# Admission limits for the concurrent memory and attention head tasks, and slot counts of their scratch tiles, in a manually scheduled mLSTM/attention block

A Trainium2 kernel in Tile, reviewed for correctness before it was run.

## The reference

~~~python
import jax, jax.numpy as jnp
from jax import lax
import numpy as np
D_MODEL = 2048
BATCH = 1
SEQ = 256
DEPTH = 1
PLE_DIM = 256
M_HEADS = 4
M_QK_DIM = 128
M_V_DIM = 256
M_CONV = 4
M_CHUNK = 64
F_BIAS_LO = 3.0
F_BIAS_HI = 6.0
A_HEADS = 8
A_HEAD_DIM = 128
MOBA_BLOCK = 256
MOBA_TOPK = 3
A_QCHUNK = 16
ROPE_THETA = 500000.0
ROPE_DIM = A_HEAD_DIM // 4
D_FF = 4 * D_MODEL
EPS = 1e-6
M_QK_W = M_HEADS * M_QK_DIM
M_V_W = M_HEADS * M_V_DIM
A_W = A_HEADS * A_HEAD_DIM
SPLITS = (M_QK_W, M_QK_W, M_V_W, M_V_W, M_HEADS, M_HEADS, A_W, A_W, A_W, D_MODEL, D_MODEL)
IN_WIDTH = M_QK_W * 2 + M_V_W * 2 + M_HEADS * 2 + A_W * 3 + D_MODEL * 2
kernel_name = 'hybrid_mlstm_moba_block'
def rmsnorm(x, g):
    x32 = x.astype(jnp.float32)
    y = x32 * lax.rsqrt(jnp.mean(x32 * x32, axis=-1, keepdims=True) + EPS)
    return (y * g.astype(jnp.float32)).astype(x.dtype)
def to_heads(t, n):
    b, s, _ = t.shape
    return t.reshape(b, s, n, -1).transpose(0, 2, 1, 3)
def causal_dwconv(x, w, b):
    y = lax.conv_general_dilated(
        x, w[:, None, :].astype(x.dtype), window_strides=(1,), padding=[(M_CONV - 1, 0)],
        dimension_numbers=('NWC', 'WIO', 'NWC'), feature_group_count=x.shape[-1])
    return y + b.astype(x.dtype)
def partial_rope(x, positions):
    half = ROPE_DIM // 2
    inv_freq = ROPE_THETA ** (-jnp.arange(half, dtype=jnp.float32) * 2.0 / ROPE_DIM)
    ang = positions.astype(jnp.float32)[:, None, :, None] * inv_freq
    cos, sin = jnp.cos(ang), jnp.sin(ang)
    xr = x[..., :ROPE_DIM].astype(jnp.float32)
    x1, x2 = xr[..., :half], xr[..., half:]
    rot = jnp.concatenate([x1 * cos - x2 * sin, x2 * cos + x1 * sin], axis=-1).astype(x.dtype)
    return jnp.concatenate([rot, x[..., ROPE_DIM:]], axis=-1)
def mlstm_chunkwise(q, k, v, i_pre, f_pre):
    B, H, S, dk = q.shape
    dv = v.shape[-1]
    L = M_CHUNK
    N = S // L
    qc = q.reshape(B, H, N, L, dk)
    kc = k.reshape(B, H, N, L, dk)
    vc = v.reshape(B, H, N, L, dv)
    ig = i_pre.reshape(B, H, N, L)
    bcum = jnp.cumsum(jax.nn.log_sigmoid(f_pre).reshape(B, H, N, L), axis=-1)
    def step(carry, xs):
        C, n, m = carry
        q_, k_, v_, ig_, b_ = xs
        qC = jnp.einsum('bhld,bhdv->bhlv', q_, C)
        qn = jnp.einsum('bhld,bhd->bhl', q_, n)
        g = b_[..., -1]
        a = g[..., None] - b_ + ig_
        m_new = jnp.maximum(g + m, jnp.max(a, axis=-1))
        w = jnp.exp(a - m_new[..., None])
        decay = jnp.exp(g + m - m_new)
        C = decay[..., None, None] * C + jnp.einsum('bhl,bhld,bhlv->bhdv', w, k_, v_)
        n = decay[..., None] * n + jnp.einsum('bhl,bhld->bhd', w, k_)
        return (C, n, m_new), (qC, qn, m)
    xs = (jnp.moveaxis(qc, 2, 0), jnp.moveaxis(kc, 2, 0), jnp.moveaxis(vc, 2, 0),
          jnp.moveaxis(ig, 2, 0), jnp.moveaxis(bcum, 2, 0))
    init = (jnp.zeros((B, H, dk, dv), jnp.float32), jnp.zeros((B, H, dk), jnp.float32),
            jnp.zeros((B, H), jnp.float32))
    _, (qC, qn, m_prev) = lax.scan(step, init, xs)
    qC = jnp.moveaxis(qC, 0, 2)
    qn = jnp.moveaxis(qn, 0, 2)
    m_prev = jnp.moveaxis(m_prev, 0, 2)
    causal = jnp.tril(jnp.ones((L, L), dtype=bool))
    dmat = jnp.where(causal, bcum[..., :, None] - bcum[..., None, :] + ig[..., None, :], -jnp.inf)
    inter = bcum + m_prev[..., None]
    m_t = jnp.maximum(inter, jnp.max(dmat, axis=-1))
    s = jnp.einsum('bhntd,bhnsd->bhnts', qc, kc) * jnp.exp(dmat - m_t[..., None])
    e_inter = jnp.exp(inter - m_t)
    num = e_inter[..., None] * qC + jnp.einsum('bhnts,bhnsv->bhntv', s, vc)
    den = e_inter * qn + jnp.sum(s, axis=-1)
    h = num / jnp.maximum(jnp.abs(den), jnp.exp(-m_t))[..., None]
    return h.reshape(B, H, S, dv)
def head_rmsnorm(h, g):
    B, H, S, dv = h.shape
    y = h * lax.rsqrt(jnp.mean(h * h, axis=-1, keepdims=True) + EPS)
    y = y * g.astype(jnp.float32).reshape(H, dv)[None, :, None, :]
    return y.transpose(0, 2, 1, 3).reshape(B, S, H * dv)
def moba_attention(q, k, v):
    B, H, S, Dh = q.shape
    BLK = MOBA_BLOCK
    NB = -(-S // BLK)
    S_pad = NB * BLK
    pad = ((0, 0), (0, 0), (0, S_pad - S), (0, 0))
    kb = jnp.pad(k, pad).reshape(B, H, NB, BLK, Dh)
    vb = jnp.pad(v, pad).reshape(B, H, NB, BLK, Dh)
    k_mean = jnp.mean(kb.astype(jnp.float32), axis=3)
    scores = jnp.einsum('bhsd,bhnd->bhsn', q.astype(jnp.float32), k_mean)
    q_blk = jnp.arange(S) // BLK
    fully_past = jnp.arange(NB)[None, :] < q_blk[:, None]
    scores = jnp.where(fully_past, scores, -jnp.inf)
    K_SEL = min(MOBA_TOPK, NB)
    _, idx = lax.top_k(scores, K_SEL)
    QC = A_QCHUNK
    Nq = S // QC
    q_ch = jnp.moveaxis(q.reshape(B, H, Nq, QC, Dh), 2, 0)
    idx_ch = jnp.moveaxis(idx.reshape(B, H, Nq, QC, K_SEL), 2, 0)
    starts = jnp.arange(Nq, dtype=jnp.int32) * QC
    bi = jnp.arange(B)[:, None, None, None]
    hi = jnp.arange(H)[None, :, None, None]
    scale = Dh ** -0.5
    def one_chunk(args):
        q_c, idx_c, start = args
        c = start // BLK
        k_sel = kb[bi, hi, idx_c]
        v_sel = vb[bi, hi, idx_c]
        k_own = lax.dynamic_index_in_dim(kb, c, axis=2, keepdims=False)
        v_own = lax.dynamic_index_in_dim(vb, c, axis=2, keepdims=False)
        lp = jnp.einsum('bhqd,bhqjld->bhqjl', q_c, k_sel).astype(jnp.float32) * scale
        lp = jnp.where((jnp.arange(K_SEL) < c)[:, None], lp, -jnp.inf)
        lo = jnp.einsum('bhqd,bhld->bhql', q_c, k_own).astype(jnp.float32) * scale
        q_pos = start + jnp.arange(QC)
        k_pos = c * BLK + jnp.arange(BLK)
        lo = jnp.where(k_pos[None, :] <= q_pos[:, None], lo, -jnp.inf)
        logits = jnp.concatenate([lp.reshape(B, H, QC, K_SEL * BLK), lo], axis=-1)
        w = jax.nn.softmax(logits, axis=-1).astype(v.dtype)
        wp = w[..., :K_SEL * BLK].reshape(B, H, QC, K_SEL, BLK)
        wo = w[..., K_SEL * BLK:]
        return (jnp.einsum('bhqjl,bhqjld->bhqd', wp, v_sel)
                + jnp.einsum('bhql,bhld->bhqd', wo, v_own))
    out = lax.map(one_chunk, (q_ch, idx_ch, starts))
    return jnp.moveaxis(out, 0, 2).reshape(B, H, S, Dh)
def setup_inputs(seed: int = 0) -> dict:
    key = jax.random.key(seed)
    ks = jax.random.split(key, 24)
    def nrm(k, shape, scale):
        return jax.random.normal(k, shape, jnp.float32) * scale
    def gain(k, shape):
        return 1.0 + 0.02 * jax.random.normal(k, shape, jnp.float32)
    f_bias = jnp.linspace(F_BIAS_LO, F_BIAS_HI, M_HEADS, dtype=jnp.float32)
    b_if = jnp.stack([0.1 * jax.random.normal(ks[4], (DEPTH, M_HEADS), jnp.float32),
                      f_bias[None, :] + 0.1 * jax.random.normal(ks[5], (DEPTH, M_HEADS), jnp.float32)],
                     axis=1)
    return {
        'x': nrm(ks[0], (BATCH, SEQ, D_MODEL), 1.0),
        'p': nrm(ks[1], (DEPTH, BATCH, SEQ, PLE_DIM), 1.0),
        'positions': jnp.broadcast_to(jnp.arange(SEQ, dtype=jnp.int32), (BATCH, SEQ)),
        'attn_norm': gain(ks[2], (DEPTH, D_MODEL)),
        'w_in': nrm(ks[3], (DEPTH, D_MODEL, IN_WIDTH), D_MODEL ** -0.5),
        'b_if': b_if,
        'conv_w': nrm(ks[6], (DEPTH, M_CONV, 2 * M_QK_W), M_CONV ** -0.5),
        'conv_b': nrm(ks[7], (DEPTH, 2 * M_QK_W), 0.01),
        'm_out_norm': gain(ks[8], (DEPTH, M_V_W)),
        'w_up_m': nrm(ks[9], (DEPTH, M_V_W, D_MODEL), M_V_W ** -0.5),
        'w_up_a': nrm(ks[10], (DEPTH, A_W, D_MODEL), A_W ** -0.5),
        'w_out': nrm(ks[11], (DEPTH, D_MODEL, D_MODEL), D_MODEL ** -0.5),
        'mlp_norm': gain(ks[12], (DEPTH, D_MODEL)),
        'w_ff1': nrm(ks[13], (DEPTH, D_MODEL, D_FF), D_MODEL ** -0.5),
        'w_ff2': nrm(ks[14], (DEPTH, D_FF, D_MODEL), D_FF ** -0.5),
        'ple_norm': gain(ks[15], (DEPTH, D_MODEL)),
        'w_ple_gate': nrm(ks[16], (DEPTH, D_MODEL, D_MODEL), D_MODEL ** -0.5),
        'w_ple_proj': nrm(ks[17], (DEPTH, PLE_DIM, D_MODEL), PLE_DIM ** -0.5),
        'final_norm': gain(ks[18], (D_MODEL,)),
    }
def reference(x, p, positions, attn_norm, w_in, b_if, conv_w, conv_b, m_out_norm, w_up_m, w_up_a,
              w_out, mlp_norm, w_ff1, w_ff2, ple_norm, w_ple_gate, w_ple_proj, final_norm):
    offs = np.cumsum(np.array(SPLITS))[:-1].tolist()
    for i in range(DEPTH):
        h = rmsnorm(x, attn_norm[i])
        z = h @ w_in[i]
        mq, mk, mv, mo, mi, mf, aq, ak, av, gm, ga = jnp.split(z, offs, axis=-1)
        qk = jax.nn.silu(causal_dwconv(jnp.concatenate([mq, mk], axis=-1), conv_w[i], conv_b[i]))
        mq, mk = qk[..., :M_QK_W], qk[..., M_QK_W:]
        i_pre = (mi.astype(jnp.float32) + b_if[i, 0].astype(jnp.float32)).transpose(0, 2, 1)
        f_pre = (mf.astype(jnp.float32) + b_if[i, 1].astype(jnp.float32)).transpose(0, 2, 1)
        hm = mlstm_chunkwise(to_heads(mq, M_HEADS).astype(jnp.float32),
                             to_heads(mk, M_HEADS).astype(jnp.float32) * (M_QK_DIM ** -0.5),
                             to_heads(mv, M_HEADS).astype(jnp.float32), i_pre, f_pre)
        hm = head_rmsnorm(hm, m_out_norm[i]).astype(x.dtype) * jax.nn.sigmoid(mo)
        qa = partial_rope(to_heads(aq, A_HEADS), positions)
        ka = partial_rope(to_heads(ak, A_HEADS), positions)
        va = to_heads(av, A_HEADS)
        ha = moba_attention(qa, ka, va)
        ha = ha.transpose(0, 2, 1, 3).reshape(x.shape[0], x.shape[1], A_W)
        merged = (jax.nn.sigmoid(gm) * (hm @ w_up_m[i])
                  + jax.nn.sigmoid(ga) * (ha @ w_up_a[i]))
        x = x + merged @ w_out[i]
        h = rmsnorm(x, mlp_norm[i])
        x = x + jnp.square(jax.nn.relu(h @ w_ff1[i])) @ w_ff2[i]
        h = rmsnorm(x, ple_norm[i])
        x = x + jax.nn.sigmoid(h @ w_ple_gate[i]) * (p[i] @ w_ple_proj[i])
    return rmsnorm(x, final_norm)
_first_inputs = setup_inputs
def setup_inputs(seed=0):
    import zlib
    import numpy as np
    out = dict(_first_inputs(seed))
    spreads = {}
    factors = {'attn_norm': 5.1,
     'conv_b': 8.0,
     'm_out_norm': 8.0,
     'mlp_norm': 3.45,
     'ple_norm': 8.0,
     'final_norm': 2.838}
    for name, (base, spread) in spreads.items():
        noise = np.random.default_rng([zlib.crc32(name.encode()), seed]).standard_normal(out[name].shape)
        drawn = base * np.exp(spread * noise) if base else spread * noise
        out[name] = __import__('jax').numpy.asarray(drawn.astype(out[name].dtype))
    for name, factor in factors.items():
        out[name] = (out[name] * factor).astype(out[name].dtype)
    return out
_drawn_inputs = setup_inputs
def setup_inputs(seed=0):
    import zlib
    import numpy as np
    out = dict(_drawn_inputs(seed))
    spreads = {}
    factors = {'conv_b': 8.0,
     'm_out_norm': 10.387,
     'ple_norm': 200.0,
     'final_norm': 22.939,
     'mlp_norm': 3.35,
     'p': 8.0,
     'w_ple_gate': 8.0,
     'w_ple_proj': 8.0}
    for name, (base, spread) in spreads.items():
        noise = np.random.default_rng([zlib.crc32(name.encode()), seed]).standard_normal(out[name].shape)
        drawn = base * np.exp(spread * noise) if base else spread * noise
        out[name] = __import__('jax').numpy.asarray(drawn.astype(out[name].dtype))
    for name, factor in factors.items():
        out[name] = (out[name] * factor).astype(out[name].dtype)
    return out
~~~

## The kernel before

This version deadlocked:

~~~text
DeadlockException: Deadlock detected!
Tile wst_2478 (needed by I-2479, InstDMACopy from kernel.py::186) is waiting for a slot of tag 'wst' (without tag= or offset=, a tile's tag is its name) of pool 'stage' (bufs=4); all of that tag's slots are held by wst_2357, wst_2384, wst_2407, wst_2438.
Tile as_2468 (needed by I-2469, InstTensorTensor from kernel.py::110) is waiting for a slot of tag 'as' (without tag= or offset=, a tile's tag is its name) of pool 'tmp' (bufs=2); all of that tag's slots are held by as_2456, as_2462.
If the tiles on a line above must be live at the same time, raise bufs= for their tag or give some of them another tag.
  line 764, in kernel: with _tile.TileContext(nc) as tc:
~~~

~~~python
from contextlib import ExitStack
import numpy as np
import concourse.bass as bass
import concourse.tile as tile
from concourse import mybir
F32 = mybir.dt.float32
F32R = mybir.dt.float32r
I32 = mybir.dt.int32
AF = mybir.ActivationFunctionType
OP = mybir.AluOpType
AX = mybir.AxisListType
D = 2048
T = 256
FF = 8192
EPS = 1e-6
NEG = -3.0e38
MH, MQK, MV = 4, 128, 256
AH, DH = 8, 128
SCALE = 128 ** -0.5
OFF = dict(mq=0, mk=512, mv=1024, mo=2048, mi=3072, mf=3076, aq=3080, ak=4104, av=5128,
           gm=6152, ga=8200)
LOOK = 3
STAGE = 4
STEP = 2.62
C_G1, C_G2, C_G3, C_G4, C_CW, C_CB, C_MN, C_BIF = 0, 16, 32, 48, 64, 96, 104, 112
NCOL = 113
K_ID, K_CA, K_CB, K_FR, K_SG, NCON = 0, 128, 384, 768, 769, 770
def plan():
    g = []
    for n in range(2):
        g.append(("av", n))
    g += [("mq", 0), ("mk", 0), ("gate", 0), ("mv", 0), ("mv", 1), ("mo", 0), ("mo", 1)]
    for n in range(2):
        g += [("aq", n), ("ak", n)]
    for n in range(4):
        g += [("gm", n), ("um", n)]
    for n in range(4):
        g += [("ga", n), ("ua", n)]
    for n in range(4):
        g.append(("wo", n))
    for j in range(4):
        g += [("f1", 4 * j + n) for n in range(4)] + [("f2", 4 * j + n) for n in range(4)]
    for n in range(4):
        g += [("pg", n), ("pp", n)]
    return g
def pack_weights(w_in, w_up_m, w_up_a, w_out, w_ff1, w_ff2, w_pg, w_pp):
    def cut(w):
        k, n = w.shape
        per = 1024 // n
        return w.reshape(k // (128 * per), per, 128, n).transpose(0, 2, 1, 3).reshape(-1, 128, 1024)
    out = []
    for name, n in plan():
        c = slice(512 * n, 512 * n + 512)
        if name == "gate":
            w = np.zeros((D, 128), np.float32)
            w[:, 0:4] = w_in[:, OFF["mi"]:OFF["mi"] + 4]
            w[:, 32:36] = w_in[:, OFF["mf"]:OFF["mf"] + 4]
        elif name in OFF:
            o = OFF[name] + 512 * n
            w = w_in[:, o:o + 512]
        elif name == "um":
            w = w_up_m[:, c]
        elif name == "ua":
            w = w_up_a[:, c]
        elif name == "wo":
            w = w_out[:, c]
        elif name == "f1":
            w = w_ff1[:, c]
        elif name == "f2":
            j, m = divmod(n, 4)
            w = w_ff2[2048 * j:2048 * j + 2048, 512 * m:512 * m + 512]
        elif name == "pg":
            w = w_pg[:, c]
        else:
            w = w_pp[:, c]
        out.append(cut(w))
    return np.concatenate(out)
class Block:
    def __init__(self, ctx, tc, aps):
        self.tc, self.nc, self.d = tc, tc.nc, aps
        E = ctx.enter_context
        self.cp = E(tc.tile_pool(name="const", bufs=1))
        self.sp = E(tc.tile_pool(name="stage", bufs=STAGE))
        self.wp = E(tc.tile_pool(name="w", bufs=LOOK + 1))
        self.bp = E(tc.tile_pool(name="blk", bufs=36))
        self.gp = E(tc.tile_pool(name="g4", bufs=11))
        self.tp = E(tc.tile_pool(name="tmp", bufs=2))
        self.pd = E(tc.tile_pool(name="pd", bufs=5, space=bass.MemoryType.PSUM))
        self.ps = E(tc.tile_pool(name="ps", bufs=3, space=bass.MemoryType.PSUM))
        self.at = self.vt = 0.0
        self.now = 0
        self.tasks = []
        self.done = set()
        self.open = 0
        self.forced = []
    @staticmethod
    def n(ap):
        r = 1
        for s in ap.shape[1:]:
            r *= s
        return r
    def act(self, out, in_, func, **kw):
        self.at += (self.n(out) + 112) / 1200
        self.nc.scalar.activation(out, in_, func, **kw)
    def copy(self, out, in_):
        self.at += (self.n(out) + 112) / 1200
        self.nc.scalar.copy(out, in_)
    def tt(self, out, a, b, op):
        self.vt += (self.n(out) + 66) / 960
        self.nc.vector.tensor_tensor(out, a, b, op=op)
    def ts(self, out, a, s1, s2, op0, op1=None):
        self.vt += (self.n(out) + 66) / 960
        if op1 is None:
            self.nc.vector.tensor_scalar(out, a, s1, None, op0)
        else:
            self.nc.vector.tensor_scalar(out, a, s1, s2, op0, op1)
    def stt(self, out, a, s, b, op0, op1):
        self.vt += (self.n(out) + 66) / 960
        self.nc.vector.scalar_tensor_tensor(out, a, s, b, op0, op1)
    def recip(self, out, in_):
        self.vt += (8 * self.n(out) + 66) / 960
        self.nc.vector.reciprocal(out, in_)
    def mm(self, out, lhsT, rhs, start=True, stop=True):
        self.nc.tensor.matmul(out, lhsT=lhsT, rhs=rhs, start=start, stop=stop)
    def spawn(self, gen, front=False):
        t = [gen, 0]
        if front:
            self.tasks.insert(0, t)
        else:
            self.tasks.append(t)
    def advance(self, t):
        try:
            w = next(t[0])
            t[1] = self.now + (w or 0)
        except StopIteration:
            self.tasks.remove(t)
    def side(self):
        lim = (self.now + 1) * STEP + 0.4
        self.at = max(self.at, self.now * STEP)
        self.vt = max(self.vt, self.now * STEP)
        moved = True
        while moved:
            moved = False
            for t in list(self.tasks):
                if t[1] > self.now:
                    continue
                if max(self.at, self.vt) >= lim:
                    return
                self.advance(t)
                moved = True
    def force(self, what):
        self.forced.append((self.now, what))
        before = len(self.tasks)
        assert before, what
        for t in list(self.tasks):
            if t in self.tasks:
                t[1] = self.now
                self.advance(t)
    def wait(self, *keys):
        while not all(k in self.done for k in keys):
            yield 1
    def bank(self):
        while self.open >= 3:
            yield 1
        self.open += 1
        return self.ps.tile([128, 512], F32, name="side")
    def free(self):
        self.open -= 1
    def split(self, blk, src, gain=None):
        if gain is None:
            self.copy(blk[:, 0:T], src)
            self.tt(blk[:, T:], src, blk[:, 0:T].bitcast(F32), OP.subtract)
        else:
            self.act(blk[:, 0:T], src, AF.Copy, scale=gain)
            self.stt(blk[:, T:], src, gain, blk[:, 0:T].bitcast(F32), OP.mult, OP.subtract)
    def blk(self):
        return self.bp.tile([128, 512], F32R, name="blk")
    def dma(self, i):
        if i >= self.nchunk:
            return
        t = self.sp.tile([128, 1024], F32, name="wst")
        self.stage[i] = t
        parts = 2 if i == 0 else 1
        for a in range(parts):
            c = slice(1024 // parts * a, 1024 // parts * (a + 1))
            self.nc.sync.dma_start(out=t[:, c], in_=self.d["w"][i][:, c])
    def prep(self, i):
        if i >= self.nchunk:
            return
        s = self.stage.pop(i)
        h = self.wp.tile([128, 1024], F32R, name="wh")
        l = self.wp.tile([128, 1024], F32R, name="wl")
        parts = 2 if i == 0 else 1
        for a in range(parts):
            c = slice(1024 // parts * a, 1024 // parts * (a + 1))
            self.copy(h[:, c], s[:, c])
            self.tt(l[:, c], s[:, c], h[:, c].bitcast(F32), OP.subtract)
        self.w[i] = (h, l)
        self.dma(i + STAGE)
    def load_x(self, q, parts=1):
        t = self.new4()
        self.x[q] = t
        n = 4 // parts
        for a in range(parts):
            c = slice(n * a, n * a + n)
            self.nc.sync.dma_start(out=t[:, c], in_=self.d["x"][:, 4 * q + n * a:4 * q + n * a + n])
    def xt(self, k):
        return self.x[k // 4][:, k % 4]
    def square_in(self, key, src, first):
        sq = self.tp.tile([128, T], F32, name="sq", bufs=2)
        self.act(sq, src, AF.Square)
        if first:
            self.acc[key] = self.tp.tile([128, T], F32, name="nacc", bufs=1)
            self.nc.vector.tensor_copy(self.acc[key], sq)
            self.vt += 0.2
        else:
            self.tt(self.acc[key], self.acc[key], sq, OP.add)
    def rsqrt(self, y, v):
        s = self.tp.tile(list(v.shape), F32, name="rs_s")
        self.act(s, v, AF.Sqrt)
        self.recip(y, s)
        self.tt(s, y, y, OP.mult)
        self.tt(s, s, v, OP.mult)
        self.ts(s, s, -0.5, 1.5, OP.mult, OP.add)
        self.tt(y, y, s, OP.mult)
    def spread(self, out, col):
        rd = self.tp.tile([128, 2, 128], F32, name="rd", bufs=2)
        for b in range(2):
            self.ts(rd[:, b], self.ident, col[:, b:b + 1], None, OP.mult)
        return rd
    def stats(self, key, gap=1):
        ps = yield from self.bank()
        for b in range(2):
            self.mm(ps[:, b:b + 1], self.acc[key][:, 128 * b:128 * b + 128], self.ones[:, 0:1])
        if gap:
            yield gap
        v = self.tp.tile([128, 2], F32, name="st_v")
        self.ts(v, ps[:, 0:2], 1.0 / D, EPS, OP.mult, OP.add)
        y = self.cp.tile([128, 2], F32, name=f"r{key}")
        self.rsqrt(y, v)
        self.rcol[key] = y
        rd = self.spread(None, y)
        if gap:
            yield gap
        self.mm(ps[:, 256:512], self.ones, rd.rearrange("p b t -> p (b t)"))
        if gap:
            yield gap
        rb = self.tp.tile([128, T], F32, name="rb")
        self.copy(rb, ps[:, 256:512])
        self.free()
        self.rb[key] = rb
        self.done.add(f"rb{key}")
    def by_token(self, g4, key):
        self.tt(g4, g4, self.rb[key][:, None, :].broadcast_to([128, 4, T]), OP.mult)
    def gather(self, dst, ps):
        lo = self.tp.tile([128, T], F32, name="lo", bufs=4)
        self.copy(lo, ps[:, T:512])
        self.tt(dst, ps[:, 0:T], lo, OP.add)
    def new4(self):
        return self.gp.tile([128, 4, T], F32, name="g4")
    def evac(self, name, n, ps):
        if name in ("av", "mv"):
            for b in range(2):
                t = self.bp.tile([128, 512], F32, name="blk")
                self.act(t, ps[b], AF.Copy, scale=self.rcol[1][:, b:b + 1])
                self.val[name, n, b] = t
            self.done.add(f"{name}{n}")
        elif name == "gate":
            g = self.tp.tile([128, T], F32, name="gates", bufs=1)[0:36]
            lo = self.tp.tile([128, T], F32, name="lo", bufs=4)
            self.copy(lo[0:36], ps[0][0:36, T:512])
            self.tt(g, ps[0][0:36, 0:T], lo[0:36], OP.add)
            self.spawn(self.gates(g), front=True)
        elif name in ("mq", "mk", "mo", "aq", "ak", "gm", "ga"):
            g4 = self.new4()
            for m in range(4):
                self.gather(g4[:, m], ps[m])
            self.val[name, n] = g4
            self.spawn({"mq": self.conv, "mk": self.conv, "aq": self.rope, "ak": self.rope,
                        "mo": self.sigm, "gm": self.sigm, "ga": self.sigm}[name](name, n))
        elif name in ("um", "ua"):
            g4 = self.new4()
            for m in range(4):
                self.gather(g4[:, m], ps[m])
            self.spawn((self.merge_m if name == "um" else self.merge_a)(n, g4), front=True)
        elif name in ("wo", "f2"):
            last = name == "wo" or n >= 12
            key, gain = (2, C_G2) if name == "wo" else (3, C_G3)
            g = n % 4
            for m in range(4):
                x = self.xt(4 * g + m)
                self.tt(x, x, ps[m][:, 0:T], OP.add)
                self.tt(x, x, ps[m][:, T:512], OP.add)
            if last:
                self.spawn(self.next_operand(key, gain, g), front=True)
        elif name == "f1":
            g4 = self.new4()
            for m in range(4):
                self.gather(g4[:, m], ps[m])
            self.spawn(self.hidden(n, g4), front=True)
        elif name == "pg":
            g4 = self.new4()
            for m in range(4):
                self.gather(g4[:, m], ps[m])
            self.by_token(g4, 3)
            self.act(g4, g4, AF.Sigmoid)
            self.val[name, n] = g4
        elif name == "pp":
            g4 = self.val.pop(("pg", n))
            for m in range(4):
                pp = self.tp.tile([128, T], F32, name="hmt", bufs=2)
                self.gather(pp, ps[m])
                x = self.xt(4 * n + m)
                self.tt(pp, pp, g4[:, m], OP.mult)
                self.tt(x, x, pp, OP.add)
                self.square_in(4, x, n == 0 and m == 0)
                self.act(x, x, AF.Copy, scale=self.col(C_G4 + 4 * n + m))
    def col(self, c):
        return self.cols[:, c:c + 1]
    def first_stats(self):
        for k in range(16):
            self.square_in(1, self.xt(k), k == 0)
            yield
        yield 1
        yield from self.stats(1)
    def next_operand(self, key, gain, g):
        store = self.opd[f"u{key}"]
        for m in range(4):
            k = 4 * g + m
            store[k] = self.blk()
            self.split(store[k], self.xt(k), self.col(gain + k))
            yield
        for m in range(4):
            k = 4 * g + m
            self.square_in(key, self.xt(k), k == 0)
            yield
        if g == 3:
            yield 1
            yield from self.stats(key)
    def hidden(self, n, g4):
        yield from self.wait("rb2")
        store = self.opd["hid", n // 4]
        for m in range(4):
            z = g4[:, m]
            self.tt(z, z, self.rb[2], OP.mult)
            self.stt(z, z, 0.0, z, OP.max, OP.mult)
            b = self.blk()
            self.split(b, z)
            store[4 * (n % 4) + m] = b
            yield
    def tables(self):
        tab = self.new4()
        pos = tab[0:32, 0].bitcast(I32)
        self.nc.scalar.dma_start(out=pos, in_=self.d["pos"].broadcast_to([32, T]))
        yield 2
        ang, n = tab[0:32, 1], tab[0:32, 2]
        self.nc.vector.tensor_copy(ang, pos)
        self.ts(ang, ang, self.con[0:32, K_FR:K_FR + 1], None, OP.mult)
        self.ts(n, ang, float(np.float32(1.0 / (2.0 * np.pi))), 12582912.0, OP.mult, OP.add)
        self.ts(n, n, -12582912.0, None, OP.add)
        yield
        c1, c2, c3 = 6.25, 0.03125, 0.0019350051879882812
        for c in (c1, c2, c3, 2.0 * np.pi - c1 - c2 - c3):
            self.stt(ang, n, -float(c), ang, OP.mult, OP.add)
        yield
        pi = float(np.nextafter(np.float32(np.pi), np.float32(0)))
        self.ts(ang, ang, pi, -pi, OP.min, OP.max)
        self.sin = self.cp.tile([32, T], F32, name="sin")
        self.cos = self.cp.tile([32, T], F32, name="cos")
        self.act(self.sin, ang, AF.Sin)
        self.act(n, ang, AF.Sin, scale=0.5)
        self.act(n, n, AF.Square)
        self.ts(self.cos, n, -2.0, 1.0, OP.mult, OP.add)
        self.ts(self.sin, self.sin, self.con[0:32, K_SG:K_SG + 1], None, OP.mult)
        self.done.add("rot")
    def rope(self, name, n):
        yield from self.wait("rb1", "rot")
        g4 = self.val[name, n]
        self.by_token(g4, 1)
        yield
        r = g4[0:32]
        sh = self.new4()[0:32]
        mask = [(i + 16) % 32 for i in range(32)]
        self.nc.vector.stream_shuffle(sh, r, mask)
        self.vt += 1.13
        yield
        self.tt(sh, sh, self.sin[:, None, :].broadcast_to([32, 4, T]), OP.mult)
        yield
        self.tt(r, r, self.cos[:, None, :].broadcast_to([32, 4, T]), OP.mult)
        yield
        self.tt(r, r, sh, OP.add)
        self.done.add(f"{name}{n}")
        if name == "ak":
            yield 1
            for h in range(4 * n, 4 * n + 4):
                self.spawn(self.attend(h))
    def sigm(self, name, n):
        yield from self.wait("rb1")
        self.by_token(self.val[name, n], 1)
        yield
        yield from self.wait("mem")
        self.act(self.val[name, n], self.val[name, n], AF.Sigmoid)
        self.done.add(f"{name}{n}")
    def conv(self, name, n):
        yield from self.wait("rb1")
        g4 = self.val[name, n]
        self.by_token(g4, 1)
        yield
        a4 = self.new4()
        t0 = 0 if name == "mq" else 4
        for m in range(4):
            w = lambda j: self.col(C_CW + 4 * (t0 + m) + j)
            self.act(a4[:, m], g4[:, m], AF.Identity, scale=w(3), bias=self.col(C_CB + t0 + m))
            for s in (1, 2, 3):
                self.stt(a4[:, m, s:], g4[:, m, 0:T - s], w(3 - s), a4[:, m, s:], OP.mult, OP.add)
            yield
        self.act(g4, a4, AF.Sigmoid)
        yield
        self.stt(a4.rearrange("p m t -> p (m t)"), a4.rearrange("p m t -> p (m t)"),
                 1.0 if name == "mq" else SCALE, g4.rearrange("p m t -> p (m t)"),
                 OP.mult, OP.mult)
        self.val[name, n] = a4
        self.done.add(name)
    def gates(self, g):
        yield from self.wait("rb1", "mq", "mk")
        rows = self.new4()
        self.tt(g, g, self.rb[1][0:36], OP.mult)
        self.nc.scalar.preload_act_table_set("natural_log_exp_and_others")
        ii, ff, ab, F = (rows[0:4, k] for k in range(4))
        self.act(ii, g[0:4], AF.Identity, bias=self.cols[0:4, C_BIF:C_BIF + 1])
        self.act(ff, g[32:36], AF.Identity, bias=self.cols[32:36, C_BIF:C_BIF + 1])
        yield
        self.act(ab, ff, AF.Abs)
        self.act(ab, ab, AF.Exp, scale=-1.0)
        self.act(ab, ab, AF.Ln, bias=1.0)
        yield
        self.stt(ab, ff, 0.0, ab, OP.min, OP.subtract)
        self.nc.vector.tensor_tensor_scan(F, self.ones4, ab, 0.0, OP.mult, OP.add)
        self.vt += 0.6
        u, M = ii, ff
        self.tt(u, ii, F, OP.subtract)
        yield
        self.nc.vector.tensor_tensor_scan(M, u, u, 0.0, OP.max, OP.max)
        self.vt += 0.6
        self.tt(F, F, M, OP.add)
        self.ts(M, M, -1.0, None, OP.mult)
        yield 1
        ps = yield from self.bank()
        for b in range(2):
            c = slice(128 * b, 128 * b + 128)
            self.nc.tensor.transpose(ps[:, 4 * b:4 * b + 4], u[:, c], self.ident[0:4, 0:4])
            self.nc.tensor.transpose(ps[:, 8 + 4 * b:12 + 4 * b], F[:, c], self.ident[0:4, 0:4])
        yield 1
        self.ucol = self.cp.tile([128, 8], F32, name="ucol")
        self.emcol = self.cp.tile([128, 8], F32, name="emcol")
        self.nc.vector.tensor_copy(self.ucol, ps[:, 0:8])
        self.act(self.emcol, ps[:, 8:16], AF.Exp, scale=-1.0)
        self.free()
        self.nM = M
        self.den = self.cp.tile([128, 8], F32, name="den")
        self.msq = self.cp.tile([128, 8], F32, name="msq")
        self.num = {}
        for h in range(MH):
            self.spawn(self.memory(h))
        self.spawn(self.read_out())
    def memory(self, h):
        yield from self.wait("mv0" if h < 2 else "mv1")
        q, k = self.val["mq", 0][:, h], self.val["mk", 0][:, h]
        bc = yield from self.bank()
        self.mm(bc[:, 0:256], self.ident[0:4, h:h + 1].broadcast_to([4, 128]), self.nM)
        yield 1
        dm = self.tp.tile([128, 384], F32, name="dm")
        self.tt(dm[:, 0:256], bc[:, 0:256], self.maskA, OP.add)
        self.tt(dm[:, 256:384], bc[:, 128:256], self.maskA[:, 0:128], OP.add)
        self.free()
        self.act(dm[:, 0:256], dm[:, 0:256], AF.Exp, bias=self.ucol[:, h:h + 1])
        self.act(dm[:, 256:384], dm[:, 256:384], AF.Exp, bias=self.ucol[:, 4 + h:5 + h])
        yield
        st = yield from self.bank()
        self.mm(st[:, 0:256], k[:, 0:128], q)
        self.mm(st[:, 256:384], k[:, 128:256], q[:, 128:256])
        yield 1
        self.tt(dm, st[:, 0:384], dm, OP.mult)
        self.free()
        yield 1
        nm = yield from self.bank()
        v = [self.val["mv", h // 2, b] for b in range(2)]
        for f in range(2):
            c = slice(256 * (h % 2) + 128 * f, 256 * (h % 2) + 128 * f + 128)
            self.mm(nm[:, 256 * f:256 * f + 256], v[0][:, c], dm[:, 0:256], stop=False)
            self.mm(nm[:, 256 * f + 128:256 * f + 256], v[1][:, c], dm[:, 256:384], start=False)
        yield
        d = yield from self.bank()
        one = self.ones[:, 0:1]
        self.mm(d[:, 0:1], dm[:, 0:128], one)
        self.mm(d[:, 1:2], dm[:, 128:256], one, stop=False)
        self.mm(d[:, 1:2], dm[:, 256:384], one, start=False)
        yield 1
        sq = self.tp.tile([128, 512], F32, name="nsq", bufs=1)
        self.act(sq, nm, AF.Square)
        nu = self.bp.tile([128, 512], F32, name="blk")
        self.nc.vector.tensor_copy(nu, nm)
        self.vt += 0.6
        self.num[h] = nu
        self.free()
        yield 1
        for b in range(2):
            for f in range(2):
                c = slice(256 * f + 128 * b, 256 * f + 128 * b + 128)
                self.mm(d[:, 2 + b:3 + b], sq[:, c], one, start=f == 0, stop=f == 1)
        yield 1
        self.nc.vector.tensor_copy(self.den[:, 2 * h:2 * h + 2], d[:, 0:2])
        self.nc.vector.tensor_copy(self.msq[:, 2 * h:2 * h + 2], d[:, 2:4])
        self.free()
        self.done.add(f"mem{h}")
    def read_out(self):
        yield from self.wait(*[f"mem{h}" for h in range(MH)])
        w = lambda k: self.tp.tile([128, 8], F32, name=k, bufs=1)
        nd, t, rr = w("ro_n"), w("ro_t"), w("ro_r")
        self.act(nd, self.den, AF.Abs)
        self.tt(nd.rearrange("p (h b) -> p h b", b=2), nd.rearrange("p (h b) -> p h b", b=2),
                self.emcol.rearrange("p (b h) -> p h b", b=2), OP.max)
        self.ts(nd, nd, 3.0e38, None, OP.min)
        self.recip(nd, nd)
        self.stt(t, self.msq, 1.0 / MV, nd, OP.mult, OP.mult)
        self.tt(t, t, nd, OP.mult)
        self.ts(t, t, EPS, None, OP.add)
        self.rsqrt(rr, t)
        self.tt(rr, rr, nd, OP.mult)
        self.done.add("mem")
        yield
        yield from self.wait("mo0", "mo1")
        for h in range(MH):
            rd = self.spread(None, rr[:, 2 * h:2 * h + 2])
            yield 1
            ps = yield from self.bank()
            self.mm(ps[:, 0:256], self.ones, rd.rearrange("p b t -> p (b t)"))
            yield 1
            for f in range(2):
                k = 2 * h + f
                a = self.tp.tile([128, T], F32, name="hmt", bufs=2)
                self.stt(a, self.num[h][:, 256 * f:256 * f + 256], self.col(C_MN + k),
                         ps[:, 0:256], OP.mult, OP.mult)
                self.tt(a, a, self.val["mo", k // 4][:, k % 4], OP.mult)
                self.opd["hm"][k] = self.blk()
                self.split(self.opd["hm"][k], a)
                if f:
                    self.free()
                yield
    def attend(self, h):
        n, m = divmod(h, 4)
        q, k = self.val["aq", n][:, m], self.val["ak", n][:, m]
        ps = yield from self.bank()
        self.mm(ps[:, 0:128], q[:, 0:128], k[:, 0:128])
        self.mm(ps[:, 128:384], q[:, 128:256], k)
        yield 1
        s = self.tp.tile([128, 384], F32, name="as")
        self.tt(s, ps[:, 0:384], self.maskB, OP.add)
        self.free()
        mx = self.tp.tile([128, 4], F32, name="amx")
        self.nc.vector.reduce_max(mx[:, 0:1], s[:, 0:128], axis=AX.X)
        self.nc.vector.reduce_max(mx[:, 1:2], s[:, 128:384], axis=AX.X)
        self.vt += 0.55
        self.ts(mx[:, 0:2], mx[:, 0:2], -SCALE, None, OP.mult)
        yield
        for b, c in enumerate((slice(0, 128), slice(128, 384))):
            self.act(s[:, c], s[:, c], AF.Exp, scale=SCALE, bias=mx[:, b:b + 1],
                     accum_out=mx[:, 2 + b:3 + b])
        self.done.add(f"at{h}")
        self.recip(mx[:, 2:4], mx[:, 2:4])
        self.ts(s[:, 0:128], s[:, 0:128], mx[:, 2:3], None, OP.mult)
        self.ts(s[:, 128:384], s[:, 128:384], mx[:, 3:4], None, OP.mult)
        yield 1
        tr = yield from self.bank()
        for b in range(3):
            c = slice(128 * b, 128 * b + 128)
            self.nc.tensor.transpose(tr[:, c], s[:, c], self.ident)
        yield 1
        pt = self.tp.tile([128, 384], F32, name="apt")
        self.copy(pt, tr[:, 0:384])
        self.free()
        yield 1
        o = yield from self.bank()
        c = slice(128 * m, 128 * m + 128)
        self.mm(o[:, 0:256], self.val["av", n, 0][:, c], pt[:, 0:256], stop=False)
        self.mm(o[:, 128:256], self.val["av", n, 1][:, c], pt[:, 256:384], start=False)
        yield 1
        self.opd["ha"][h] = self.blk()
        self.split(self.opd["ha"][h], o[:, 0:T])
        self.free()
    def merge_m(self, n, m4):
        yield from self.wait(f"gm{n}")
        gm = self.val.pop(("gm", n))
        self.tt(m4, m4, gm, OP.mult)
        self.val["um", n] = m4
    def merge_a(self, n, a4):
        yield from self.wait(f"ga{n}")
        m4, ga = self.val.pop(("um", n)), self.val.pop(("ga", n))
        for m in range(4):
            self.tt(a4[:, m], a4[:, m], ga[:, m], OP.mult)
            self.tt(a4[:, m], a4[:, m], m4[:, m], OP.add)
            b = self.blk()
            self.split(b, a4[:, m])
            self.opd["mg"][4 * n + m] = b
            yield
    def load_p(self):
        pin = self.new4()
        self.nc.sync.dma_start(out=pin[:, 0:2], in_=self.d["p"])
        yield 4
        for k in range(2):
            self.opd["p"][k] = self.blk()
            self.split(self.opd["p"][k], pin[:, k])
            yield
    def operand(self, name, n):
        return {"um": "hm", "ua": "ha", "wo": "mg", "f1": "u2", "f2": ("hid", n // 4),
                "pg": "u3", "pp": "p"}.get(name, "u1")
    def run(self):
        nc, d = self.nc, self.d
        groups = plan()
        chunks = []
        for name, n in groups:
            c = {"gate": 2, "um": 4, "ua": 4, "pp": 1}.get(name, 8)
            chunks += [(name, n, i, c) for i in range(c)]
        self.nchunk = len(chunks)
        assert self.nchunk == d["w"].shape[0]
        self.stage, self.w, self.val, self.acc, self.rb, self.rcol = {}, {}, {}, {}, {}, {}
        self.opd = {k: {} for k in ("u1", "u2", "u3", "hm", "ha", "mg", "p")}
        for j in range(4):
            self.opd["hid", j] = {}
        self.cols = self.cp.tile([128, NCOL], F32, name="cols")
        nc.scalar.dma_start(out=self.cols, in_=d["cols"])
        self.x = {}
        self.dma(0)
        self.load_x(0, 2)
        for q in range(1, 4):
            self.dma(q)
            self.load_x(q)
        self.con = self.cp.tile([128, NCON], F32, name="con")
        nc.scalar.dma_start(out=self.con, in_=d["con"])
        self.ident = self.con[:, K_ID:K_ID + 128]
        self.maskA = self.con[:, K_CA:K_CA + 256]
        self.maskB = self.con[:, K_CB:K_CB + 384]
        self.ones = self.cp.tile([128, 128], F32, name="ones")
        nc.vector.memset(self.ones, 1.0)
        self.ones4 = self.cp.tile([4, T], F32, name="ones4")
        nc.vector.memset(self.ones4, 1.0)
        def load_u(k):
            self.opd["u1"][k] = self.blk()
            self.split(self.opd["u1"][k], self.xt(k), self.col(C_G1 + k))
        load_u(0)
        self.prep(0)
        load_u(1)
        self.prep(1)
        for k in range(2, 4):
            load_u(k)
        self.prep(2)
        self.spawn(self.first_stats())
        self.spawn(self.tables())
        banks = {}
        for i, (name, n, c, nch) in enumerate(chunks):
            self.now = i
            if i < 6:
                load_u(2 * i + 4)
                load_u(2 * i + 5)
            if c == 0 and name == "ua":
                self.load_x(n)
            if c == 0 and (name, n) == ("f2", 8):
                self.spawn(self.load_p())
            self.prep(i + LOOK)
            h, l = self.w.pop(i)
            src = self.opd[self.operand(name, n)]
            per = 8 if name == "gate" else 2
            width = 1024 // per
            for k in range(per):
                while c * per + k not in src:
                    self.force((name, n, c))
            if name in ("av", "mv"):
                if c == 0:
                    banks = [self.pd.tile([128, 512], F32, name="acc") for _ in range(2)]
                order = [(k, b) for k in range(per) for b in range(2)]
                if c == nch - 1:
                    order = [(k, b) for b in range(2) for k in range(per)]
                for k, b in order:
                    kk = c * per + k
                    wc = slice(width * k, width * k + width)
                    a = src[kk]
                    ah = a[:, 128 * b:128 * b + 128]
                    al = a[:, T + 128 * b:T + 128 * b + 128]
                    self.mm(banks[b], ah, h[:, wc], start=kk == 0, stop=False)
                    self.mm(banks[b], ah, l[:, wc], start=False, stop=False)
                    self.mm(banks[b], al, h[:, wc], start=False, stop=kk == 15)
            else:
                nm = width // 128
                if c == 0:
                    banks = [None] * nm
                for m in range(nm):
                    if c == 0:
                        banks[m] = self.pd.tile([128, 512], F32, name="acc")
                    for k in range(per):
                        kk = c * per + k
                        wc = slice(width * k + 128 * m, width * k + 128 * m + 128)
                        a = src[kk]
                        self.mm(banks[m], h[:, wc], a, start=kk == 0, stop=False)
                        self.mm(banks[m][:, 0:T], l[:, wc], a[:, 0:T], start=False,
                                stop=kk == nch * per - 1)
            if c == nch - 1:
                if name in ("av", "mv"):
                    while 1 not in self.rcol:
                        self.force((name, n, "r"))
                if name == "pg":
                    while 3 not in self.rb:
                        self.force((name, n, "rb"))
                self.evac(name, n, banks)
            self.side()
        while self.tasks:
            self.force("end")
        for _ in self.stats(4, gap=0):
            pass
        for q in range(4):
            self.by_token(self.x[q], 4)
            nc.sync.dma_start(out=d["out"][:, 4 * q:4 * q + 4], in_=self.x[q])
def body(tc, aps):
    with ExitStack() as ctx:
        b = Block(ctx, tc, aps)
        ctx.enter_context(tc.manual_schedule())
        b.run()
        return b
def lay_out(x, p, positions, attn_norm, w_in, b_if, conv_w, conv_b, m_out_norm, w_up_m, w_up_a,
            w_out, mlp_norm, w_ff1, w_ff2, ple_norm, w_ple_gate, w_ple_proj, final_norm):
    f = np.float32
    tiles = lambda v: np.asarray(v).reshape(-1, 128).T
    feat = lambda a: np.ascontiguousarray(
        np.asarray(a).T.reshape(-1, 128, T).transpose(1, 0, 2))
    bif = np.zeros((128, 1), f)
    bif[0:4, 0] = np.asarray(b_if)[0, 0]
    bif[32:36, 0] = np.asarray(b_if)[0, 1]
    cw = np.asarray(conv_w)[0].reshape(4, 8, 128).transpose(2, 1, 0).reshape(128, 32)
    cols = np.concatenate([tiles(attn_norm), tiles(mlp_norm), tiles(ple_norm), tiles(final_norm),
                           cw, tiles(conv_b), tiles(m_out_norm), bif], axis=1)
    con = np.zeros((128, NCON), f)
    con[:, K_ID:K_ID + 128] = np.eye(128, dtype=f)
    i = np.arange(128)
    con[:, K_CA:K_CA + 128][i[None, :] < i[:, None]] = NEG
    con[:, K_CB:K_CB + 128][i[None, :] > i[:, None]] = NEG
    con[:, K_CB + 256:K_CB + 384][i[None, :] > i[:, None]] = NEG
    con[0:32, K_FR] = f(500000.0) ** (-(np.arange(32) % 16).astype(f) * f(2.0) / f(32.0))
    con[0:16, K_SG], con[16:32, K_SG] = -1.0, 1.0
    c = np.ascontiguousarray
    return {
        "x": feat(np.asarray(x)[0]), "p": feat(np.asarray(p)[0, 0]),
        "pos": c(np.asarray(positions).reshape(1, T)), "cols": c(cols), "con": con,
        "w": pack_weights(*[np.asarray(w)[0] for w in (w_in, w_up_m, w_up_a, w_out, w_ff1, w_ff2,
                                                       w_ple_gate, w_ple_proj)]),
    }
def kernel(**inputs):
    import concourse.bacc as _bacc
    import concourse.tile as _tile
    from concourse.bass_utils import run_bass_kernel_spmd as _run
    nc = _bacc.Bacc("TRN2", target_bir_lowering=False, num_devices=1)
    arrays = lay_out(**inputs)
    aps = {n: nc.dram_tensor(n, a.shape, mybir.dt.from_np(a.dtype), kind="ExternalInput").ap()
           for n, a in arrays.items()}
    aps["out"] = nc.dram_tensor("out_0_dram", (128, 16, T), F32, kind="ExternalOutput").ap()
    with _tile.TileContext(nc) as tc:
        body(tc, aps)
    r = _run(nc, [arrays], core_ids=[0])
    out = np.asarray(r.results[0]["out_0_dram"])
    return np.ascontiguousarray(out.transpose(1, 0, 2).reshape(D, T).T)[None]
~~~

## The change

The kernel runs a whole transformer block as a stream of weight chunks on TensorE and interleaves side work as Python generator tasks under a manual schedule. The change adds `enter` and `leave`, which admit at most two `memory` heads and two `attend` heads at a time. The number of heads in flight then matches the two slots of their `tmp` tiles. The scratch tile `nsq` also goes from one slot to the pool's two, so both admitted memory heads can hold one.

~~~diff
--- before.py
+++ after.py
@@ -91,8 +91,9 @@
         self.now = 0
         self.tasks = []
         self.done = set()
         self.open = 0
+        self.inside = {}
         self.forced = []
     @staticmethod
     def n(ap):
         r = 1
@@ -163,8 +164,14 @@
         while self.open >= 3:
             yield 1
         self.open += 1
         return self.ps.tile([128, 512], F32, name="side")
+    def enter(self, kind, limit=2):
+        while self.inside.get(kind, 0) >= limit:
+            yield 1
+        self.inside[kind] = self.inside.get(kind, 0) + 1
+    def leave(self, kind):
+        self.inside[kind] -= 1
     def free(self):
         self.open -= 1
     def split(self, blk, src, gain=None):
         if gain is None:
@@ -464,8 +471,9 @@
             self.spawn(self.memory(h))
         self.spawn(self.read_out())
     def memory(self, h):
         yield from self.wait("mv0" if h < 2 else "mv1")
+        yield from self.enter("mem")
         q, k = self.val["mq", 0][:, h], self.val["mk", 0][:, h]
         bc = yield from self.bank()
         self.mm(bc[:, 0:256], self.ident[0:4, h:h + 1].broadcast_to([4, 128]), self.nM)
         yield 1
@@ -495,9 +503,9 @@
         self.mm(d[:, 0:1], dm[:, 0:128], one)
         self.mm(d[:, 1:2], dm[:, 128:256], one, stop=False)
         self.mm(d[:, 1:2], dm[:, 256:384], one, start=False)
         yield 1
-        sq = self.tp.tile([128, 512], F32, name="nsq", bufs=1)
+        sq = self.tp.tile([128, 512], F32, name="nsq")
         self.act(sq, nm, AF.Square)
         nu = self.bp.tile([128, 512], F32, name="blk")
         self.nc.vector.tensor_copy(nu, nm)
         self.vt += 0.6
@@ -512,8 +520,9 @@
         self.nc.vector.tensor_copy(self.den[:, 2 * h:2 * h + 2], d[:, 0:2])
         self.nc.vector.tensor_copy(self.msq[:, 2 * h:2 * h + 2], d[:, 2:4])
         self.free()
         self.done.add(f"mem{h}")
+        self.leave("mem")
     def read_out(self):
         yield from self.wait(*[f"mem{h}" for h in range(MH)])
         w = lambda k: self.tp.tile([128, 8], F32, name=k, bufs=1)
         nd, t, rr = w("ro_n"), w("ro_t"), w("ro_r")
@@ -549,8 +558,9 @@
                 yield
     def attend(self, h):
         n, m = divmod(h, 4)
         q, k = self.val["aq", n][:, m], self.val["ak", n][:, m]
+        yield from self.enter("att")
         ps = yield from self.bank()
         self.mm(ps[:, 0:128], q[:, 0:128], k[:, 0:128])
         self.mm(ps[:, 128:384], q[:, 128:256], k)
         yield 1
@@ -587,8 +597,9 @@
         yield 1
         self.opd["ha"][h] = self.blk()
         self.split(self.opd["ha"][h], o[:, 0:T])
         self.free()
+        self.leave("att")
     def merge_m(self, n, m4):
         yield from self.wait(f"gm{n}")
         gm = self.val.pop(("gm", n))
         self.tt(m4, m4, gm, OP.mult)
~~~

## The check

The check is the build for the chip, then a run in the instruction-level simulator with its race detector on. The run must end, and the outputs must be finite and agree with the reference within bounds. The ways it can end:

A. it passes
B. a data race: two accesses to the same memory (SBUF, PSUM or DRAM) that nothing orders, a PSUM bank conflict among them
C. a semaphore race: a wait that different increments can meet, or an increment or clear that is not ordered with a wait and can change what the wait sees
D. deadlock or hang: instructions wait on each other for ever, whether the build finds the cycle, the simulator stops, or the run times out
E. NaN or inf turns up in an output or on the way
F. wrong values: finite, but they differ from the reference by more than the check allows
G. a read of memory that was never written or still holds another tile's data, or an access out of bounds
H. the build refuses the kernel: no space, an operand or instruction that the hardware rules do not allow, or a check of the builder such as low-precision accumulation
I. the chip stops the program with an error

## The review, before the run

**Highest risk: slot liveness in written order.** Under `manual_schedule` a tile needs a slot at its first write. It must not wait on a tile whose last access is written later on the same engine, or depends on work that is.

- **Old failure.** Three `attend` tasks could each take a PSUM bank (`while self.open >= 3`) and then a third `as` was written against two slots. Now `yield from self.enter("att")` precedes the first bank. `self.leave("att")` follows the last split. So at most two `as`, `amx` and `apt` tiles are open, which fits.
- **`dm`, `nsq`.** At most two heads lie between `enter("mem")` and `leave("mem")`, and each tag has two slots.
- **`side` PSUM.** `open` is capped at 3, equal to `bufs=3`. Banks and frees balance: memory 4/4, attend 3/3, stats, gates and each `read_out` head 1/1. Only `memory` holds one bank (`nm`) while asking for another (`d`). Two such heads leave a third bank, and every other holder frees without needing another, so the generators cannot stall.
- **`acc` PSUM.** At most 4 of 5 banks are live, because evacuation is written before the next group.
- **`wh`/`wl`/`wst`.** `prep(i + 3)` leaves chunks i..i+3 live, 4 of 4. `dma(i + STAGE)` is written after its slot's last read.

**`blk`, 36 slots, the place deserving least trust.**
- In the head phase: u1 16, `av` at most 4, `num` 4−r, `hm` 2r, `ha` a. With a=7 and `av` down to 2 this is 29+r, at most 33. While `mv` is still live it is at most 33 too.
- In the merge phase, `merge_a(2)` runs during ga3: u1 16 + `ha` 8 + `mg` 12 = 36, exactly full. `hm` died at um3, and `merge_a(3)` starts only after u1 and `ha` are dead.
- Later: mg 16 + u2 12 = 28; u2 16 + hid 16 + p 2 = 34; hid 16 + p 2 + u3 12 = 30.

**`g4`, 11 slots.** Even if `read_out` lags, mo 2 + aq/ak 4 + two rope temporaries + gm0 + um0 gives 10. The ua phase holds about 7. The FF phase holds x 4 plus at most 4 hidden plus `pin`. Two-at-a-time attention takes roughly ten chunks per four heads. `aq0`/`ak0` therefore die around chunk 96, well before ua0 at 154.

**Termination of `force`.** Waiting heads poll with `yield 1` and lower heads come first in the list, so progress continues. aq's rope is always ahead of ak's.

**Space.** About 7 KiB const, 16 stage, 32 w, 72 blk, 44 g4 and 27 tmp come to roughly 198.5 KiB, including 2 KiB more for `nsq`. The Trainium skill's SBUF page gives about 208 KiB usable.

**PSUM bits and banks.** Safe.
- In `nm`, `o` and `d`, each `start=False` matmul directly follows its own starting matmul, so a later start clears only finished groups.
- ACT and DVE both read `nm`, and both read the gate transpose bank. The dependency tracker orders accesses to the same bank.

**Uninitialised reads.** None found. `ps[:, 0:16]`, `d[:, 0:4]`, all four `g4` slices and the 36 gate rows (zero weights in 4..31) are written before use.

**Numerics.**
- With 256 tokens there is one attention block, so plain causal softmax is right.
- The global scan with `max(0, u)` reproduces the chunked stabiliser started at m=0.
- NEG=-3e38 stays finite after the adds.
- The residual doubt is the steep PLE gate: the norm gain of 1600 and the weight factor of 8 give a pre-sigmoid spread near 12800. The hi/lo split keeps three of the four products, so only a few hundred elements near zero should feel the rounding.

**Rest.** The earlier version was traced in full before its scheduler stopped, so instruction-level builder checks on the unchanged code have already run. The back end and simulator have not.

Chances: A 0.68, B 0.04, C 0.01, D 0.09, E 0.02, F 0.08, G 0.02, H 0.05, I 0.01.

Forecast: A

## The result

The version passed the check.

## Why

**The failure that the change removes.** In code order, the holders `as_2456` and `as_2462` come first, the waiter `as_2468` next, and `wst_2478` last.

- Each `attend` head first writes `s` with `self.tt(s, ps[:, 0:384], self.maskB, OP.add)`. It reads `s` last in the transposes, at least two yields later.
- Three PSUM banks let three heads reach that first write, against two slots. The third `tensor_tensor` therefore waited for tiles whose remaining accesses were written behind it, some of them on VectorE.
- `wst_2478` appears to be a consequence. `prep` releases a stage tile through a VectorE subtract, and that would also sit behind the waiting instruction.

**What orders it now.** `yield from self.enter("att")` stands before `ps = yield from self.bank()`, and `self.leave("att")` stands after the last split. Every `as`, `amx` and `apt` tile of a head lives between the two, so `limit=2` equals `bufs=2`. A third head's first write is then written after a finished head's last read.

**Slips that could have broken it (none was run).**
- `limit=3` for `att` would again let three heads reach the two-slot `as`.
- `leave` moved up to the first `self.free()` would let a third `as` be written before the transposes.
- `enter` placed after `bank()` could leave all three banks with heads waiting at the door. The two admitted heads could then get no bank and never leave, and `force` would spin. As written, a waiting head holds no bank and no scratch slot, though its q and k tiles stay live.

**Memory heads.** `dm` lies between `enter("mem")` and `leave("mem")`, with two slots for two heads. The limit also rules out a hold-and-wait over banks: a head holds `nm` while it asks for `d`, so three such heads would take all three banks. Two leave a third, and every other holder frees its bank without asking for another. No run shows three memory heads in flight at once.

**Tight neighbours.**
- `blk` can be exactly full at one point by the count: u1 16, `ha` 8 and `mg` 12 make 36. `merge_a(3)` is spawned only after the `ua` 3 matmuls, which are the last reads of `ha`; u1 was last read in `ga` 3. One more tile kept alive at that peak would find no slot.
- `g4` has 11 slots. Limiting attention can keep q and k tiles alive longer, but the pass shows that they still fit.
- Three `side` banks match `while self.open >= 3`.

**Values.** Nothing in the arithmetic changed. The pass shows that the hi/lo weight split and the steep gate stay within bounds.

**Not settled.**
- The edits were not run one by one. The earlier message names only `as` and `wst`, so the `att` limit is the part the evidence ties to the failure.
- The second `nsq` slot may be slack. As long as head 0 stays ahead, it frees `nm`, head 1 then takes `d` and yields, and head 0, earlier in the list, writes its last reads of `nsq` before head 1 writes its own. If head 1 wins a bank while head 0 is still polling, that order need not hold. One slot with the limits in place was not run.

## On a chip

The simulator pass is not a measurement of accuracy on silicon. The Trainium skill's page "ScalarE: Activation LUTs" describes functions such as `Exp` and `Sqrt` as table-driven cubic fits with per-function error budgets, the one for `Sqrt` being loose. The gate's very large pre-sigmoid spread, which follows from the input scales in the reference, is one place where matmul rounding could show; nothing shown measures it on a chip.

## The review in hindsight

The review forecast a pass, and the version passed. The deciding step was that `yield from self.enter("att")` "precedes the first bank" and `self.leave("att")` "follows the last split". This ties the number of open heads to the two slots each of `as`, `amx` and `apt`. The second useful step was to look for a hold-and-wait over banks in `memory` and to find that two such heads leave a third bank, which its other users give back.

There are two modest flaws. The slot count skipped `lo`, `rd`, `rb` and `hmt`, among other small `tmp` tiles. These four are safe because `lo` and `hmt` are used up within one step, `rd` has at most two users, and `rb` keys two apart do not overlap, but the review does not say so. The estimate that "only a few hundred elements near zero should feel the rounding" was given without its arithmetic.

## What to carry to other kernels

When generator tasks are interleaved into a manually ordered stream, check how many tasks can be between a tile's first write and its last read at one time, and compare that number with the tag's slots. The earlier message shows a third head's `as` waiting for one of two slots when the build deadlocked; the code's three banks are what could let that head in.

Place an admission gate before the task takes any other resource, and release it after the last access of every tile it protects. Then recount the neighbouring pools, since a tighter limit can keep the tasks' inputs alive longer.
